# A change to a kernel

A Trainium2 kernel in raw Bass. Each change is traced through the code before it is run; then its result is given, and at the end why.

## The inputs

From the reference program:

~~~python
D_MODEL = 1024
BATCH = 1
SEQ = 128
DEPTH = 1
DEC_BATCH = 1
DEC_SEQ = 512
PAST_LEN = 128
GRID_W = 64
CONV_WIDTH = D_MODEL // 2
DN_HEADS = 4
DN_DK = (D_MODEL // 2) // DN_HEADS
DN_DV = (D_MODEL // 2) // DN_HEADS
DN_KEY = DN_HEADS * DN_DK
DN_VAL = DN_HEADS * DN_DV
CHUNK = 64
D_FF = 2816
N_MOD = 9
EPS = 1e-6
PROJ_DIM = 3 * CONV_WIDTH + 2 * DN_KEY + 2 * DN_VAL + 4 * DN_HEADS
SPLITS = [CONV_WIDTH, 2 * CONV_WIDTH, 3 * CONV_WIDTH,
          3 * CONV_WIDTH + 2 * DN_KEY + DN_VAL,
          3 * CONV_WIDTH + 2 * DN_KEY + 2 * DN_VAL]
kernel_name = "hybrid_conv_gdn_macaron_diffusion_step"
_drawn_inputs = setup_inputs
def setup_inputs(seed: int = 0) -> dict:
    key = jax.random.key(seed)
    ks = jax.random.split(key, 24)
    nrm = lambda k, shape, s: jax.random.normal(k, shape, jnp.float32) * s
    gain = lambda k, shape: 1.0 + 0.02 * jax.random.normal(k, shape, jnp.float32)
    dt = jnp.exp(jax.random.uniform(ks[15], (DEPTH, 2, DN_HEADS), jnp.float32,
                                    np.log(1e-3), np.log(1e-1)))
    return {
        "x_prompt": nrm(ks[0], (BATCH, SEQ, D_MODEL), 1.0),
        "x_sample": nrm(ks[1], (DEC_BATCH, DEC_SEQ, D_MODEL), 1.0),
        "state_dn_fwd": nrm(ks[2], (DEC_BATCH, DEPTH, DN_HEADS, DN_DK, DN_DV), 1.0),
        "state_dn_bwd": nrm(ks[3], (DEC_BATCH, DEPTH, DN_HEADS, DN_DK, DN_DV), 1.0),
        "c": nrm(ks[4], (DEC_BATCH, D_MODEL), 1.0),
        "c_ctx": nrm(ks[5], (D_MODEL,), 1.0),
        "w_ada": nrm(ks[6], (DEPTH, D_MODEL, N_MOD * D_MODEL), 0.5 * D_MODEL ** -0.5),
        "b_ada": nrm(ks[7], (DEPTH, N_MOD * D_MODEL), 0.02),
        "norm_ffn1": gain(ks[8], (DEPTH, D_MODEL)),
        "w_ffn1_in": nrm(ks[9], (DEPTH, D_MODEL, 2 * D_FF), D_MODEL ** -0.5),
        "w_ffn1_out": nrm(ks[10], (DEPTH, D_FF, D_MODEL), D_FF ** -0.5),
        "norm_mix": gain(ks[11], (DEPTH, D_MODEL)),
        "w_mix_in": nrm(ks[12], (DEPTH, D_MODEL, PROJ_DIM), D_MODEL ** -0.5),
        "conv_w": nrm(ks[13], (DEPTH, 3, CONV_WIDTH), 3 ** -0.5),
        "dn_conv_w": nrm(ks[14], (DEPTH, 3, 2 * DN_KEY + DN_VAL), 3 ** -0.5),
        "dn_a_log": jnp.log(jax.random.uniform(ks[16], (DEPTH, 2, DN_HEADS), jnp.float32, 1.0, 16.0)),
        "dn_dt_bias": dt + jnp.log(-jnp.expm1(-dt)),
        "dn_norm": gain(ks[17], (DEPTH, DN_DV)),
        "w_mix_out": nrm(ks[18], (DEPTH, CONV_WIDTH + DN_VAL, D_MODEL), (CONV_WIDTH + DN_VAL) ** -0.5),
        "norm_ffn2": gain(ks[19], (DEPTH, D_MODEL)),
        "w_ffn2_in": nrm(ks[20], (DEPTH, D_MODEL, 2 * D_FF), D_MODEL ** -0.5),
        "w_ffn2_out": nrm(ks[21], (DEPTH, D_FF, D_MODEL), D_FF ** -0.5),
        "norm_final": gain(ks[22], (D_MODEL,)),
    }
def setup_inputs(seed=0):
    import zlib
    import numpy as np
    out = dict(_drawn_inputs(seed))
    spreads = {}
    factors = {'state_dn_bwd': 2.887,
     'norm_ffn1': 8.0,
     'dn_norm': 64.0,
     'norm_ffn2': 21.738,
     'norm_final': 7.935}
    for name, (base, spread) in spreads.items():
        noise = np.random.default_rng([zlib.crc32(name.encode()), seed]).standard_normal(out[name].shape)
        drawn = base * np.exp(spread * noise) if base else spread * noise
        out[name] = __import__('jax').numpy.asarray(drawn.astype(out[name].dtype))
    for name, factor in factors.items():
        out[name] = (out[name] * factor).astype(out[name].dtype)
    return out
~~~

## The kernel

This version passes the check below. Parts that the changes do not touch are left out, as marked.

~~~python
from contextlib import ExitStack
import numpy as np
import concourse.bass as bass
from concourse import mybir
F32 = mybir.dt.float32
F32R = mybir.dt.float32r
BF16 = mybir.dt.bfloat16
ALU = mybir.AluOpType
ACT = mybir.ActivationFunctionType
P = 128
D = 1024
KD = D // P
TP, TS = 128, 512
T = TP + TS
TH = T // 2
NC = T // P
FF = 2816
CUT = 3
# ... lines 19 to 25 stand in the diff
CW = D // 2
QKV0 = 3 * CW
Z0 = QKV0 + 3 * CW
AB0 = Z0 + CW
NAB = 4 * HEADS
# ... lines 31 to 41 left out
U_F1I = 0
U_F1O = U_F1I + 2 * NP[0]
U_MI = U_F1O + 3 * KD
# ... lines 45 to 48 left out
U_IN, U_OUT = (U_F1I, U_F2I), (U_F1O, U_F2O)
A_F1I = 0
A_F1O = A_F1I + 2 * NP[0]
# ... lines 52 to 84 left out
def hybrid_layer(nc, x_prompt, x_sample, state_f, state_b, c, c_ctx, w_ada, b_ada, norm1, w1i, w1o, norm_mix,
# ... lines 86 to 88 left out
    with ctx:
        sem = lambda name: ctx.enter_context(nc.semaphore(name))
        place = {"at": 16512}
        def sb(name, shape, dt, at=None):
            size = int(np.prod(shape[1:])) * (2 if dt == BF16 else 4)
            if at is None:
                at = place["at"]
                place["at"] += (size + 31) // 32 * 32
            return nc.alloc_sbuf_tensor_at(name, shape, dt, offset=at)
        x = sb("x", [P, KD, T], F32)
        at_h = place["at"]
# ... lines 100 to 111 left out
        rinv = sb("rinv", [P, T + 2], F32)
        at_ssq = place["at"]
        ssq = sb("ssq", [P, T], F32)
        mod = sb("mod", [P, 9 * KD, 2], F32)
        gain = sb("gain", [P, 3, KD, 2], F32)
        gate = sb("gate", [P, 3, KD, 2], F32)
        vec = sb("vec", [P, NROWS], F32)
        bada = sb("bada", [P, 9 * KD], F32)
        ident = sb("ident", [P, P], F32)
        ones = sb("ones", [P, 1], F32)
# ... lines 122 to 129 stand in the diff
        xin = sb("xin", [P, NC, D], F32, at=at_g)
        xsq = sb("xsq", [P, NC, D], F32, at=at_g + 24 * KB)
        vrow = sb("vrow", [NROWS, P], F32, at=at_g + 20 * KB)
        brow = sb("brow", [9 * KD, P], F32, at=at_g + 20 * KB + 512)
        at_ada = at_g + (KF + 8) * 4 * T
        ADA = 4
        ada_w = sb("ada_w", [P, ADA, 2048], F32, at=at_ada)
# ... lines 137 to 142 stand in the diff
        yc = sb("yc", [P, 4, T], F32, at=at_g + 16 * B)
        ot = sb("ot", [P, HEADS, T], F32, at=at_g + 20 * B)
        wab = sb("wab", [P, KD, NAB], F32, at=at_g + 20 * B)
        wab_2 = sb("wab_2", [P, KD, 2, NAB], F32R, at=at_g + 20 * B + 512)
        abt = sb("abt", [2 * NAB, T + 2], F32, at=at_g + 20 * B + 1536)
# ... lines 148 to 170 left out
        for name, width in (("ab", NC * NAB), ("adt", 16)):
# ... lines 172 to 221 left out
        GB = KF * B
        g32 = sb("g32", [P, KF, T], F32, at=at_g)
        g2_lo = sb("g2_lo", [P, KF, T], F32R, at=at_g)
        g2_hi = sb("g2_hi", [P, KF, T], F32R, at=at_g + GB)
# ... lines 226 to 245 left out
        p1, u2, u3 = ssq[:, 0:TH], rinv[:, 0:TH], rinv[:, TH:T]
# ... lines 247 to 254 left out
        adap, adat = ps[6], ps[7]
        in_id, in_vec = sem("in_id"), sem("in_vec")
        in_x = [sem(n) for n in ("in_x0_wab", "in_x1_tri", "in_x2_lev", "in_x3_sf", "in_x4_sb")]
        in_wab, in_tri, in_lev = in_x[0:3]
        WAB_IN, TRI_IN, LEV_IN, S_IN = 16 + 16, 16 + 80, 16 + 48, 16 + 16
        pk_in, solved = sem("pk_in"), sem("solved")
        in_s = in_x[3:5]
        w_in = [sem(f"w_in{s}") for s in range(2)]
        hi_ready, lo_ready, mm_done = sem("hi_ready"), sem("lo_ready"), sem("mm_done")
# ... lines 264 to 269 stand in the diff
        hh_rdy, h_rdy, pb_rdy = sem("hh_rdy"), sem("h_rdy"), sem("pb_rdy")
        sa_rdy, gp_rdy, gh_rdy, g_rdy = sem("sa_rdy"), sem("gp_rdy"), sem("gh_rdy"), sem("g_rdy")
        x_upd = sem("x_upd")
        vsum, vhi, vlo = sem("vsum"), sem("vhi"), sem("vlo")
        r_in = [sem("r_in_even"), sem("r_in_odd")]
        sum_rdy, oh_rdy, op_rdy, pr_done = sem("sum_rdy"), sem("oh_rdy"), sem("op_rdy"), sem("pr_done")
        act_ev, dve_ev = sem("act_ev"), sem("dve_ev")
        dve_step = sem("dve_step")
        gain_rdy = sem("gain_rdy")
        def seq(engine):
            count = [0]
            def link(instruction):
                count[0] += 1
                instruction.then_inc(dve_step, 1)
                engine.wait_ge(dve_step, count[0])
            return link
        cv_rdy, qs_rdy, q2_rdy, ssm, ss_rdy, st_rdy, qn_rdy = (sem(n) for n in (
            "cv_rdy", "qs_rdy", "q2_rdy", "ssm", "ss_rdy", "st_rdy", "qn_rdy"))
        k_mm, u_read, kk_rdy = sem("k_mm"), sem("u_read"), sem("kk_rdy")
        cc_rdy, u_rdy, uc_rdy, y_rdy, z_rdy = (sem(n) for n in ("cc_rdy", "u_rdy", "uc_rdy", "y_rdy", "z_rdy"))
        wab_h, wab_rdy, ab_mm, ab_ev = (sem(n) for n in (
            "wab_h", "wab_rdy", "ab_mm", "ab_ev"))
        tok_tr, tok_evA, tok_evB = sem("tok_tr"), sem("tok_evA"), sem("tok_evB")
        act_g, dve_g, gsum = sem("act_g"), sem("dve_g"), sem("gsum")
        pair = lambda n: [sem(f"{n}{d}") for d in range(2)]
        row_rdy, erow_rdy, rowm, dt_rdy, lt_rdy, qk_rdy = (pair(n) for n in (
            "row_rdy", "erow_rdy", "rowm", "dt_rdy", "lt_rdy", "qk_rdy"))
        x_mm, xm_rdy, tr_mm, tt_mm, t_rdy, lev_rdy = (sem(n) for n in (
# ... lines 298 to 300 left out
        re_rdy, rc_rdy, eq_rdy, e_rdy, wa_rdy, wc_rdy, ls_rdy = (sem(n) for n in (
            "re_rdy", "rc_rdy", "eq_rdy", "e_rdy", "wa_rdy", "wc_rdy", "ls_rdy"))
        in_sel, st_sel, SEL_ST = pair("in_sel"), sem("st_sel"), 16 * 8
        st_lt, in_lt = sem("st_lt"), sem("in_lt")
# ... lines 305 to 307 left out
        osq_rdy, oq_rdy, osum, ort_rdy, orr_rdy, oz_rdy, ob_mm, on_rdy, yh_rdy, yl_rdy = (sem(n) for n in (
            "osq_rdy", "oq_rdy", "osum", "ort_rdy", "orr_rdy", "oz_rdy", "ob_mm", "on_rdy", "yh_rdy", "yl_rdy"))
        xg_rdy, y_tr, y_ev, y_fin, out_done = (sem(n) for n in (
# ... lines 311 to 319 left out
        SA0 = (0, NP[0])
# ... lines 321 to 340 left out
        def solved_part(b, part, d):
            m, size = 16 * chunks_of(b), P * HEADS * BS * chunks_of(b)
            src = x_of[b] if (part == 0) == (d == 1) else sub["xt"]
# ... lines 344 to 352 left out
        def _(sp):
            for t in range(NC):
                src = x_prompt[0] if t == 0 else x_sample[0, (t - 1) * P:t * P, :]
                sp.dma_start(xin[:, t, :], src).then_inc(in_x[t], 16)
            def load_w(u, slot, src, kt, wait=True):
                if wait:
                    sp.wait_ge(lo_ready, u - 1)
                sp.dma_start(w_raw[:, slot, 0:kt * P].rearrange("p (k f) -> p k f", k=kt),
                             src).then_inc(w_in[slot], 16)
            ada_v = w_ada[0].rearrange("(k p) f -> p k f", p=P)
            def load_ada(n, s, k, col, width):
                if not (isinstance(n, int) and n < ADA):
                    sp.wait_ge(ada_mm, n - ADA + 1)
                sp.dma_start(ada_w[:, s, 0:width], ada_v[:, k, bass.ds(col, width)]).then_inc(ada_in[s], 16)
            def load_half(n, j, col):
                if n >= ADA:
                    sp.wait_ge(ada_mm, n - ADA + 1)
                sp.dma_start(ada_w[:, n % ADA, :].rearrange("p (k f) -> p k f", k=2),
                             ada_v[:, 2 * j:2 * j + 2, col:col + D]).then_inc(ada_in[n % ADA], 16)
            def load_quarter(n, j, col):
                sp.dma_start(ada_w[:, n, :].rearrange("p (k f) -> p k f", k=4),
                             ada_v[:, 4 * j:4 * j + 4, col:col + 512]).then_inc(ada_in[n], 16)
            w_in_v = [w[0].rearrange("(k p) f -> p k f", p=P) for w in (w1i, w2i)]
            w_out_v = [w[0].rearrange("(k p) f -> p k f", p=P) for w in (w1o, w2o)]
            for j in range(2):
                load_quarter(j, j, D)
            for u in range(2):
                load_w(u, u, w_in_v[0][:, :, u * FF:u * FF + P], KD, wait=False)
            for j in range(2):
                load_quarter(2 + j, j, D + 512)
            for j in range(4):
                load_half(4 + j, j, 0)
            def load_in(i):
# ... lines 386 to 399 stand in the diff
                        k0, k1 = KO[q % 3]
                        load_w(u0 + 6 * jj + q, q % 2, src[:, k0:k1, bass.ds(2 * P * jj + P * (q // 3), P)], k1 - k0)
            def load_pair(f, s, q, cols):
                for b in range(2):
                    dst = raw_of(f, s, q)[:, b, :].rearrange("p (k f) -> p k f", k=KD)
                    sp.dma_start(dst, w_in_v[f][:, :, cols(b)]).then_inc(r_in[q], 16)
            pair_cols = lambda i: lambda b: slice(P * i + b * FF, P * i + b * FF + P)
            def load_pairs(f):
                sp.wait_ge(mm_done, U_OUT[f])
                load_pair(f, S0[f] + 1, 1, pair_cols(NP[f] + 1))
                with sp.Fori(S0[f] // 2 + 1, SE[f] // 2) as r:
                    for q in range(2):
# ... lines 412 to 421 stand in the diff
                i, d = divmod(g, 2)
                n = step(PREPARED[i], d)
                if d == 1 and i % 2 == 0:
                    for e in range(0 if i else 1, 2):
# ... lines 426 to 444 left out
            def unpack(b):
                sp.wait_ge(solved, b + 1)
                for part in (0, 2) if b == 0 else range(4):
                    for d in range(2):
                        dst, src = solved_part(b, part, d)
                        sp.dma_start(dst, src).then_inc(st_sel, 16)
# ... lines 451 to 548 left out
            for t in range(NC):
                sp.wait_ge(*((y_fin, 1), (y_ev, KD + 1), (y_fin, 2), (y_ev, KD + 3), (y_fin, 3))[t])
                dst = y_prompt[0] if t == 0 else y_sample[0, (t - 1) * P:t * P, :]
                sp.dma_start(dst, yo[:, t, :]).then_inc(out_done, 16)
            sp.wait_ge(out_done, 16 * NC + 32)
        @block.tensor
        def _(pe):
            def unit(u, slot, kt, hi, lo, a_slot, start=True, stop=True, k0=0, h_wait=None, wide=True,
# ... lines 557 to 601 left out
            pe.transpose(ps[0][:, P:P + 9 * KD], brow[:, :], ident[0:9 * KD, 0:9 * KD]).then_inc(vec_tr, 1)
            for t in range(2, NC):
                turn_x(t)
            def ada_step(n, k):
                pe.wait_ge(ada_in[n % ADA], 16 * (n // ADA + 1))
                for g in range(4):
                    last = pe.matmul(adap[32 * g:32 * g + 32, 0:512], ccol[:, k, :],
                                     ada_w[:, n % ADA, g * 512:(g + 1) * 512], start=k == 0, stop=k == KD - 1)
                last.then_inc(ada_mm, 1)
            def half_step(n, j):
                pe.wait_ge(ada_in[n % ADA], 16 * (n // ADA + 1))
                for k in range(2 * j, 2 * j + 2):
                    for g in range(4):
                        at = D * (k % 2) + g * 256
                        last = pe.matmul(adap[32 * g:32 * g + 32, 0:256], ccol[:, k, :], ada_w[:, n % ADA, at:at + 256],
                                         start=k == 0, stop=k == KD - 1)
                last.then_inc(ada_mm, 1)
            def quarter_step(n, j):
                pe.wait_ge(ada_in[n], 16)
                for k in range(4 * j, 4 * j + 4):
                    for g in range(4):
                        at = 512 * (k % 4) + g * P
# ... lines 624 to 636 stand in the diff
            ada_turn(0, 1)
            pe.wait_ge(x_ev, 2 * NC)
            spread(0)
            quarter_step(2, 0)
            def first_pair():
# ... lines 642 to 649 left out
                between = {0: lambda: quarter_step(3, 1), 1: lambda: ada_turn(1, 1), 5: lambda: half_step(4, 0),
                           6: lambda: half_step(5, 1), 7: lambda: half_step(6, 2)}
# ... lines 652 to 659 left out
                ada_turn(2, 2)
                pe.wait_ge(gain_rdy, 3)
# ... lines 662 to 672 left out
            def swiglu_in(i, u0, a0, after=(lambda: None, lambda: None)):
                for b in range(2):
                    acc_wait(a0 // 2 + i, b)
                    unit(u0 + 2 * i + b, b, KD, h_hi, h_lo, b)
                    after[b]()
            def ada_steps(s, half):
# ... lines 679 to 694 stand in the diff
                for k in range(4):
                    wh, wl = (t[:, k * P:k * P + P] for t in w[0:2])
                    for n, (a, m) in enumerate(((wh, v[0]), (wh, v[1]), (wl, v[0]))):
                        last = pe.matmul(to, a, m[:, k, :], start=not again and k == 0 and n == 0, stop=k == 3 and n == 2,
                                         skip_group_check=again)
                last.then_inc(pr_done, 1)
            def seven(f, s, q):
                X, Y, Z, W = xyzw[q]
                T1, T2, T3, T4 = (V[f][n] for n in ("T1", "T2", "T3", "T4"))
                first = isinstance(s, int) and s == S0[f]
                early = isinstance(s, int) and s < S0[f] + 2
                if early:
                    acc_wait(A_OUT[f] // 2 - 2 + (1 if first else 2), 0)
                    pe.wait_ge(*tl_rdy(f, 4 if first else 6))
                else:
                    pe.wait_ge(*c11_rdy(s - 2))
                product(s, 0, X, A11, b11_g if first else B11)
# ... lines 712 to 714 left out
                if early:
                    acc_wait(A_OUT[f] // 2 - 2 + (1 if first else 2), 1)
# ... lines 717 to 732 left out
            def strassen(f):
# ... lines 734 to 736 left out
                with pe.Fori(S0[f] // 2 + 1, SE[f] // 2) as r:
                    for q in range(2):
                        seven(f, 2 * r + q, q)
            def banks_free(f):
                def wait(j):
                    if j == 0:
                        pe.wait_ge(*c11_rdy(SE[f] - 1))
                        pe.wait_ge(*u2_rdy(SE[f] - 1))
                    elif j == 1:
                        pe.wait_ge(*c21_rdy(SE[f] - 1))
                        pe.wait_ge(*c12_rdy(SE[f] - 1))
                return wait
            strassen(0)
            def swiglu_out(u0, a0, g0, g_hi, g_lo, before=lambda j: None, after=lambda j: None, upto=KD):
                for j in range(upto):
                    s = j % 2
                    before(j)
                    acc_wait(a0 // 2 + j // 2, s)
                    for b, (k0, k1) in enumerate(KO):
# ... lines 756 to 762 stand in the diff
                    pe.wait_ge(qn_rdy, NC)
                    pe.wait_ge(dve_g, 2)
                else:
                    pe.wait_ge(dt_rdy[d], n)
                for h in range(HEADS):
                    last = pe.matmul(hs(ps[4 + d], h), gsm["gc"][:, d, PREPARED[n], h:h + 1].to_broadcast([P, P]),
                                     ident[:, :], start=h == 0, stop=True, is_transpose=True, skip_group_check=True)
                last.then_inc(row_rdy[d], 1)
            def mask_row(n, d):
                if n > 0:
                    pe.wait_ge(erow_rdy[d], n)
                pe.matmul(ps[4 + d][:, :], identb[:, :], negb[:, d:d + 1, :].to_broadcast([P, HEADS, P]),
# ... lines 775 to 972 left out
            for n in range(-1, NC):
                nx, more = n + 1, n < NC - 1
# ... lines 975 to 1076 left out
            def turned(j):
                pe.wait_ge(xg_rdy, j + 1)
                if j > 0:
                    pe.wait_ge(y_ev, j)
                turn_y(j)
# ... lines 1082 to 1111 left out
        def _(act):
# ... lines 1113 to 1118 left out
            act.dma_start(ident[:, :], consts[:, C_ID:C_ID + P]).then_inc(in_id, 16)
# ... lines 1120 to 1134 left out
            nc.scalar.activation(vec[:, :], ps[0][:, 0:NROWS], ACT.Copy).then_inc(vec_rdy, 1)
            nc.scalar.activation(bada[:, :], ps[0][:, P:P + 9 * KD], ACT.Copy).then_inc(vec_rdy, 1)
            act.wait_ge(misc_set, 5)
            act.wait_ge(sq_rdy, NC)
            nc.scalar.activation(rms[:, :], rms[:, :], ACT.Sqrt, bias=eps[:, :], scale=1.0 / D).then_inc(rt_rdy, 1)
            act.wait_ge(vec_rdy, 2)
            nc.scalar.activation(ccol[:, :, 0:2], vec[:, 0:16].rearrange("p (i k) -> p k i", i=2), ACT.Silu
                                 ).then_inc(vec_rdy, 1)
            def square(n, k, wait, to=None, t0=0, t1=T):
                act.wait_ge(*wait)
                if n > KD + 1:
# ... lines 1146 to 1156 stand in the diff
                                     ).then_inc(rt_rdy, 1)
            def spread_out(m):
                act.wait_ge(sum_mm, 2 * m + 1)
# ... lines 1160 to 1166 stand in the diff
                last.then_inc(hh_rdy, 1)
            ada_out(0, P)
            for u in range(2):
                split_hi(u, u, KD, 0, first=True)
            for k in range(4):
                gained_hi(0, k)
            ada_out(1, P)
# ... lines 1174 to 1176 left out
            ada_out(2, 256)
# ... lines 1178 to 1182 left out
            def swiglu_in(i, u0, a0, i0, between=lambda: None):
                if not (isinstance(i, int) and i == 0):
                    split_hi(u0 + 2 * i + 1, 1, KD, u0 // 2 + i)
                split_hi(u0 + 2 * i + 2, 0, KD, u0 // 2 + i + 1)
                between()
                gate_in(i, a0, i0)
            def split_out(u0, q):
                k0, k1 = KO[q % 3] if q < 3 * KD or u0 == U_F2O else (0, KD)
                split_hi(u0 + q, q % 2, k1 - k0, (u0 + q) // 2)
            def normed(f, k):
                act.wait_ge(*n_rdy(f, k))
                for i, t0, t1 in GROUPS:
                    last = nc.scalar.activation(hf[:, k, t0:t1], xn[k % 2][:, t0:t1], ACT.Identity,
                                                scale=gain[:, 2 * f, k, i:i + 1], bias=mod[:, 6 * KD * f + k, i:i + 1])
                last.then_inc(vhi, 1)
            def part_hi(f, i, v, src):
                if i < 4:
                    act.wait_ge(*tsum(f, i))
                nc.scalar.activation(v[0][:, :, :], src, ACT.Copy).then_inc(vhi, 1)
# ... lines 1202 to 1214 left out
            def operand_hi(s, p, w, src):
                nc.scalar.activation(w[0][:, :], src, ACT.Copy).then_inc(oh_rdy, 1)
# ... lines 1217 to 1232 left out
            def seven(f, s, q, prep=True, before_c11=lambda: None):
                X, Y, Z, W = xyzw[q]
                first = isinstance(s, int) and s == S0[f]
# ... lines 1236 to 1241 left out
                nc.scalar.activation(p1, X, ACT.Copy).then_inc(act_ev, 1)
                hi_last(f, s, q, ((mm_done, U_OUT[f]),) * 2 if first else ((pr_done, 7 * s - 1), (pr_done, 7 * s)))
                if first:
                    part_hi(f, 5, B21, hf[:, 4:KD, 0:TH])
                    part_hi(f, 6, B22, hf[:, 4:KD, TH:T])
                    for i in range(2):
                        act.wait_ge(*tl_rdy(f, 4))
                        nc.scalar.activation(B11[i][:, :, :], b11_g[i][:, :, :].bitcast(F32), ACT.Copy).then_inc(vhi, 1)
# ... lines 1250 to 1257 left out
            def halve_hi(f, k):
                last = 7 * (SE[f] - 1)
                act.wait_ge(pr_done, last + (6 if k >= 12 else ((2, 4, 3), (2, 3, 4))[f][k // 4]))
                if k >= 20:
                    act.wait_ge(op_rdy, 7 * SE[f])
                act.wait_ge(*g_made(f, k))
                nc.scalar.activation(g2_hi[:, k, :], g32[:, k, :], ACT.Copy).then_inc(gh_rdy, 1)
            def strassen(f):
# ... lines 1266 to 1273 left out
                def out_early():
                    act.wait_ge(pr_done, 7 * SE[f] - 6)
                    split_out(U_OUT[f], 0)
                    for k in range(0, 6):
                        halve_hi(f, k)
                seven(f, SE[f] - 1, 1, prep=False, before_c11=out_early)
                halve_hi(f, 6)
                halve_hi(f, 7)
                act.wait_ge(pr_done, 7 * SE[f] - 1)
                split_out(U_OUT[f], 1)
                halve_hi(f, 8)
                act.wait_ge(*c12_rdy(SE[f] - 1))
                nc.scalar.activation(c12, c12, ACT.Silu).then_inc(act_ev, 1)
                for k in range(9, 17):
                    halve_hi(f, k)
                split_out(U_OUT[f], 2)
# ... lines 1290 to 1308 stand in the diff
                        split_out(u0, 3 * j + 2)
                    if j < KD - 1 or more:
                        split_out(u0, 3 * j + 3)
            def after_ffn1(j):
# ... lines 1313 to 1319 stand in the diff
            split_hi(U_MI + 2, 0, KD, U_MI // 2 + 1)
            spread_out(1)
            split_hi(U_MI + 3, 1, KD, U_MI // 2 + 1)
            flat = lambda t: t[:, :, :].rearrange("p h j -> p (h j)")
# ... lines 1324 to 1327 left out
            def tok(t):
# ... lines 1329 to 1333 left out
                nc.scalar.activation(ktok[:, t, :], ps[4 if t < 2 else 1][:, :], ACT.Copy).then_inc(tok_evA, 1)
            def x_out(n, m):
# ... lines 1336 to 1338 left out
                nc.scalar.activation(flat(Xm), ps[6 if n == 0 and m < 2 else 3][:, :], ACT.Copy).then_inc(xm_rdy, 1)
            def t_out(n, m):
                act.wait_ge(tt_mm, 2 * n + m + 1)
                nc.scalar.activation(flat(Tm), ps[0][:, :], ACT.Copy).then_inc(t_rdy, 1)
            def rows_on(n):
# ... lines 1344 to 1347 left out
                for i, dst in ((2, re_of(n, 1)), (3, rc_of(n, 1))):
                    nc.scalar.activation(flat(dst), flat(Re[0]), ACT.Identity, scale=rows[:, i:i + 1]).then_inc(eq_rdy, 1)
# ... lines 1350 to 1353 left out
            for n in range(28):
                evicted = (acc_free[n % 2], A_MI // 2 + n // 2 + 1)
                if n == 4:
                    act.wait_ge(in_wab, WAB_IN)
                    nc.scalar.activation(wab_2[:, :, 0, :], wab[:, :, :], ACT.Copy).then_inc(wab_h, 1)
# ... lines 1359 to 1371 left out
                if n == 25:
                    act.wait_ge(solved, 1)
                    for part in (1, 3):
                        for d in range(2):
                            dst, src = solved_part(0, part, d)
                            act.dma_start(dst, src).then_inc(st_sel, 16)
# ... lines 1378 to 1590 left out
        def _(dve):
            link = seq(dve)
            def split_lo(u, slot, kt):
                dve.wait_ge(hi_ready, u + 1)
                nc.vector.tensor_tensor(w_lo[:, slot, 0:kt * P], w_raw[:, slot, 0:kt * P],
                                        w_hi[:, slot, 0:kt * P].bitcast(F32), ALU.subtract).then_inc(lo_ready, 1)
# ... lines 1597 to 1601 left out
            for n in range(2 * NC):
                dve.wait_ge(x_tr, n + 1)
                t, k0 = n // 2, 4 * (n % 2)
                nc.vector.tensor_copy(x[:, k0:k0 + 4, t * P:t * P + P], ps[2 + n % 4][:, :].rearrange(
                    "p (k f) -> p k f", k=4)).then_inc(x_ev, 1)
            def ada_cols(n, base, blocks):
                dve.wait_ge(ada_tr, n + 1)
                if n == 0:
                    dve.wait_ge(vec_rdy, 2)
                for b in range(blocks):
                    src = adat[:, b * P:b * P + P].rearrange("p (g i) -> p g i", i=32)
                    for i in range(2):
                        lo = base + b
                        last = nc.vector.tensor_tensor(
                            mod[:, bass.ds(lo, 4, blocks), i], src[:, :, i], bada[:, bass.ds(lo, 4, blocks)], ALU.add)
                last.then_inc(mod_rdy, 1)
            def gains(m, k0=0, k1=KD):
                row = (R_N1, R_NM, R_N2)[m]
                for i in range(2):
                    last = nc.vector.scalar_tensor_tensor(
                        out=gain[:, m, k0:k1, i], in0=mod[:, (3 * m + 1) * KD + k0:(3 * m + 1) * KD + k1, i], scalar=1.0,
                        in1=vec[:, row + k0:row + k1], op0=ALU.add, op1=ALU.mult)
                return last
            def add_squares(m, k, t0=0, t1=T):
                dve.wait_ge(sq_rdy, NC + KD * (m - 1) + k + 1)
                src = (sa, pn)[k % 2][:, t0:t1]
# ... lines 1628 to 1635 left out
            def shift_columns(m):
                sh = mod[:, 3 * m * KD:(3 * m + 1) * KD, :]
                link(nc.vector.tensor_copy(h_hi[:, :, T:T + 2], sh))
                return nc.vector.tensor_tensor(h_lo[:, :, T:T + 2], sh, h_hi[:, :, T:T + 2].bitcast(F32), ALU.subtract)
# ... lines 1640 to 1675 left out
            def split_out(u0, q):
                k0, k1 = KO[q % 3] if q < 3 * KD or u0 == U_F2O else (0, KD)
                split_lo(u0 + q, q % 2, k1 - k0)
            def normed(f, k):
                if k > 1:
                    dve.wait_ge(*hf_rdy(f, k - 2))
                nc.vector.tensor_tensor(xn[k % 2][:, :], x[:, k, :], rinv[:, 0:T], ALU.mult).then_inc(vsum, 1)
            def gate_first(f, i):
                dve.wait_ge(acc_free[1], A_IN[f] // 2 + i + 1)
                dve.wait_ge(sa_rdy, i + (SA0[f] + 1))
                dst = g32[:, i, :] if isinstance(i, int) else g32[:, bass.ds(i, 1), :].rearrange("p a t -> p (a t)")
# ... lines 1687 to 1712 left out
            def last_sum(f, s, q):
                ra = raw_of(f, s, q)[:, 0, :]
                dve.wait_ge(sum_rdy, 4 * s + 3)
                if not (isinstance(s, int) and s == S0[f]):
                    dve.wait_ge(op_rdy, 7 * s)
                nc.vector.tensor_tensor(S4f[:, :], ra[:, HW4:], S2[2][:, :], ALU.subtract).then_inc(sum_rdy, 1)
            def operand_lo(s, p, w, src):
                dve.wait_ge(oh_rdy, 7 * s + (p + 1))
                nc.vector.tensor_tensor(w[1][:, :], src, w[0][:, :].bitcast(F32), ALU.subtract).then_inc(op_rdy, 1)
            def gate_pair(f, s):
# ... lines 1723 to 1726 left out
                dst = g32[:, i, :] if isinstance(i, int) else g32[:, bass.ds(i, 1), :].rearrange("p a t -> p (a t)")
                nc.vector.tensor_tensor(dst, sa[:, 0:T], pn[:, 0:T], ALU.mult).then_inc(gp_rdy, 1)
            def seven(f, s, q, prep=True, before_c21=lambda: None):
                X, Y, Z, W = xyzw[q]
                raw = raw_of(f, s, q)
                first = isinstance(s, int) and s == S0[f]
                if not first:
                    dve.wait_ge(pr_done, 7 * s)
                    nc.vector.tensor_tensor(c12, u2, xyzw[1 - q][3], ALU.add).then_inc(dve_ev, 1)
# ... lines 1736 to 1745 left out
                nc.vector.tensor_tensor(u2, p1, Y, ALU.add).then_inc(dve_ev, 1)
# ... lines 1747 to 1751 left out
                nc.vector.tensor_tensor(u3, u2, Z, ALU.add).then_inc(dve_ev, 1)
# ... lines 1753 to 1758 left out
                nc.vector.tensor_tensor(c22, u3, W, ALU.add).then_inc(dve_ev, 1)
# ... lines 1760 to 1767 left out
                nc.vector.tensor_tensor(c21, u2, Z, ALU.add).then_inc(dve_ev, 1)
# ... lines 1769 to 1775 left out
            def strassen(f):
# ... lines 1777 to 1804 left out
                def out_early():
                    halve_lo(f, 0)
                    halve_lo(f, 1)
                    dve.wait_ge(pr_done, 7 * SE[f] - 2)
# ... lines 1809 to 1812 left out
                dve.wait_ge(pr_done, 7 * SE[f])
                nc.vector.tensor_tensor(c12, u2, xyzw[1][3], ALU.add).then_inc(dve_ev, 1)
                for k in range(4, 7):
                    halve_lo(f, k)
                gate_pair(f, SE[f] - 1)
                halve_lo(f, 7)
                split_out(U_OUT[f], 1)
                for k in range(8, 15):
                    halve_lo(f, k)
                split_out(U_OUT[f], 2)
                for k in range(15, KF):
                    halve_lo(f, k)
            def swiglu_in(i, between=lambda: None, mid=lambda: None):
                if i > 0:
                    split_lo(U_F1I + 2 * i + 1, 1, KD)
                unit_scaled(0, 2 * i, 0)
                mid()
                split_lo(U_F1I + 2 * i + 2, 0, KD)
# ... lines 1831 to 1859 stand in the diff
                        in1=x[:, j, t0:t0 + b1 - b0], op0=ALU.mult, op1=ALU.add)
# ... lines 1861 to 1881 stand in the diff
            split_lo(U_MI + 2, 0, KD)
            def taps(n):
                dve.wait_ge(cv_rdy, n + 1)
                tile = qkv_tile(n)
                before, after = (vec[:, R_DNC + 12 * w + tile:R_DNC + 12 * w + tile + 1] for w in (0, 2))
                for d, tap in ((1, before), (0, after)):
                    for g, t0, t1 in GROUPS:
                        ins = nc.vector.scalar_tensor_tensor(
                            out=cv[:, t0 + d:t1 - 1 + d], in0=cc[:, t0 + 1 - d:t1 - d], scalar=tap,
                            in1=cv[:, t0 + d:t1 - 1 + d], op0=ALU.mult, op1=ALU.add)
                    link(ins)
                dve.sem_inc(uc_rdy, 1)
            G = gsm
            def gates_first():
# ... lines 1896 to 1898 left out
                link(nc.vector.tensor_copy(G["ab"][:, :], ps[6][:, 0:NC * NAB]))
# ... lines 1900 to 1906 left out
                for d in range(2):
                    nc.vector.tensor_scalar(G["t3"][:, d], ab4[:, 2 * d + 1], -1.0, None, ALU.mult).then_inc(ab_ev, 1)
# ... lines 1909 to 1932 left out
            def prepare(i, d):
# ... lines 1934 to 1946 left out
                nc.vector.tensor_tensor(flat(QKp[d]), ps[7][:, :], flat(DT[d]), ALU.mult).then_inc(qk_rdy[d], 1)
                if d == 1 and i % 2 == 0:
                    for e in range(2):
                        dve.wait_ge(lt_rdy[e], i + 1)
                    if i == 0:
                        nc.vector.tensor_tensor(flat(LTp[1]), flat(LTp[1]), flat(LTp[0]), ALU.add).then_inc(ls_rdy, 1)
                    else:
                        for e in range(2):
                            nc.vector.tensor_tensor(flat(LTp[e]), flat(LTp[e]), flat(LTp[3 - e]), ALU.add).then_inc(ls_rdy, 1)
            def sub_start(b):
# ... lines 1957 to 1963 left out
                nc.vector.tensor_tensor(neg[half:P, :, :], u[half:P, :, :].rearrange("p a b -> p b a"),
                                        mask[half:P, :, :], ALU.mult).then_inc(u_read, 1)
# ... lines 1966 to 1987 left out
            def update(n, m):
                dve.wait_ge(tr_mm, 3 * n + m + 1)
                for i, (dst, rdy) in enumerate(((re_of(n, m), re_rdy), (rc_of(n, m), rc_rdy))):
# ... lines 1991 to 1994 left out
                    nc.vector.scalar_tensor_tensor(out=flat(dst), in0=ps[7][:, :], scalar=rows[:, 2 * m + i:2 * m + i + 1],
                                                   in1=flat(dst), op0=ALU.mult, op1=ALU.add).then_inc(rdy, 1)
            def rows_add(n):
                dve.wait_ge(rc_rdy, 2 * n + 1)
                for i, dst in enumerate((re_of(n, 1), rc_of(n, 1))):
                    dve.wait_ge(eq_rdy, 2 * n + i + 1)
                    nc.vector.scalar_tensor_tensor(out=flat(dst), in0=flat(Rc[0]), scalar=rows[:, 3 - i:4 - i],
                                                   in1=flat(dst), op0=ALU.mult, op1=ALU.add).then_inc(e_rdy, 1)
# ... lines 2003 to 2145 left out
            def o_out(n, d):
                c0 = chunk(n, d)
                dve.wait_ge(o_mm[d], n + 1)
                dst = ot[:, :, c0 * P:c0 * P + P]
# ... lines 2150 to 2152 left out
            for n in range(-1, NC):
                nx, more = n + 1, n < NC - 1
# ... lines 2155 to 2301 left out
        def _(pool):
# ... lines 2303 to 2318 left out
            def expand(dst, n, i):
                src = sel[:, n % 2, i, :].rearrange("p (h a c) -> p h a c", h=HEADS, a=1)
# ... lines 2321 to 2398 left out
~~~

## The check

Each version is built for the chip and then run in the instruction-level simulator with its race detector on. The run must end, and the outputs must be finite and agree with the reference within bounds. A version can fail by a data race, a semaphore race, a deadlock, NaN or inf, wrong values, a read of memory that it has not written, or a refusal by the build. The simulator fills memory that was never written with NaN and refuses most reads of bytes that still belong to an earlier tile.

## Change 1, to the kernel above

~~~diff
--- before.py
+++ after.py
@@ -19,7 +19,7 @@
 TCUT = CUT * P
 KF = FF // P
 KO = ((0, 8), (8, 15), (15, 22))
-NP = (10, 4)
+NP = (8, 4)
 S0 = (0, KF - NP[0])
 SE = (S0[1], S0[1] + KF - NP[1])
 HEADS = 4
@@ -122,8 +122,10 @@
         eps = sb("eps", [P, 1], F32)
         eps_o = sb("eps_o", [P, 1], F32)
         rms = sb("rms", [P, NC], F32)
+        ones_t = ones[:, 0:1].to_broadcast([P, P])
+        silu_c = sb("silu_c", [P, KD, 2], F32)
+        pick = sb("pick", [P, 33], F32)
         assert place["at"] <= 229344, place["at"]
-        ones_t = ones[:, 0:1].to_broadcast([P, P])
         KB = 1024
         def raw_of(f, s, q):
             return w_first[f] if isinstance(s, int) and s == S0[f] else (w_raw, w_more)[q]
@@ -137,6 +139,9 @@
         ada_r = sb("ada_r", [P, 512], F32, at=at_ada + ADA * 8 * KB)
         ccol = sb("ccol", [P, KD, 32], F32, at=at_ada + ADA * 8 * KB + 2048)
         assert at_ada + ADA * 8 * KB + 2048 + 1024 <= at_g + 2 * KF * 4 * T
+        cw_acc = sb("cw_acc", [P, 2, D], F32, at=at_h + 4 * 4 * (T + 2))
+        cw_raw = sb("cw_raw", [P, 2, D], F32, at=at_h + 4 * (KD + 4) * (T + 2))
+        cw_r = rinv
         B = 4 * T
         qkv = sb("qkv", [P, 12, T], F32, at=at_g)
         zs = sb("zs", [P, 4, T], F32, at=at_g + 12 * B)
@@ -264,6 +269,7 @@
         acc_free = [sem(f"acc_free{s}") for s in range(2)]
         ada_in = [sem(f"ada_in{s}") for s in range(ADA)]
         ada_mm, ada_row, ada_tr, mod_rdy = sem("ada_mm"), sem("ada_row"), sem("ada_tr"), sem("mod_rdy")
+        cw_in, ac_rdy = [sem("cw_in0"), sem("cw_in1")], sem("ac_rdy")
         misc_set, vec_tr, vec_rdy = sem("misc_set"), sem("vec_tr"), sem("vec_rdy")
         x_tr, x_ev = sem("x_tr"), sem("x_ev")
         sq_rdy, ssq_rdy, sum_mm, rt_rdy, r_rdy = (sem(n) for n in ("sq_rdy", "ssq_rdy", "sum_mm", "rt_rdy", "r_rdy"))
@@ -386,14 +392,32 @@
                 for b in range(2):
                     load_w(2 * i + b, b, w_in_v[0][:, :, P * i + b * FF:P * i + b * FF + P], KD)
             load_in(1)
-            for s in range(3):
+            for s in range(2):
                 for half in range(2):
                     for k in range(4):
                         load_ada(8 * s + (8 + 4 * half + k), k, 4 * half + k, 2 * D * s + 2 * D, 2 * D)
                     load_in(2 * s + half + 2)
             for j in range(4):
-                load_half(32 + j, j, 8 * D)
-            load_in(8)
+                load_half(24 + j, j, 6 * D)
+            load_in(NP[0] - 2)
+            def load_columns(n):
+                if n > 1:
+                    sp.wait_ge(ac_rdy, 2 * n - 2)
+                sp.dma_start(cw_raw[:, n % 2, :], ada_v[:, n % KD, (7 + n // KD) * D:(8 + n // KD) * D]
+                             ).then_inc(cw_in[n % 2], 16)
+            def load_out_columns(u0, src):
+                for q in range(3 * KD):
+                    k0, k1 = KO[q % 3]
+                    load_w(u0 + q, q % 2, src[:, k0:k1, P * (q // 3):P * (q // 3) + P], k1 - k0)
+                    if q == 2:
+                        sp.wait_ge(op_rdy, 7 * SE[0])
+                        load_columns(0)
+                        load_columns(1)
+                    j, b = divmod(q, 3)
+                    first = 4 * (j - 2)
+                    for n in {0: (first + 2,), 1: (first + 3, first + 4), 2: (first + 5,)}[b]:
+                        if 2 <= n < 2 * KD:
+                            load_columns(n)
             def load_out(u0, src):
                 with sp.Fori(0, KD // 2) as jj:
                     for q in range(6):
@@ -412,10 +436,10 @@
                         sp.wait_ge(op_rdy, 14 * r + (7 * q - 8))
                         load_pair(f, None, q, lambda b: bass.ds(2 * P * r + (P * (NP[f] - S0[f] + q) + b * FF), P))
                 sp.wait_ge(op_rdy, 7 * (SE[f] - 2) + 6)
-                load_out(U_OUT[f], w_out_v[f])
+                (load_out if f else load_out_columns)(U_OUT[f], w_out_v[f])
             sp.wait_ge(*hf_rdy(0, KD - 1))
             load_pair(0, S0[0], 0, pair_cols(NP[0]))
-            load_in(9)
+            load_in(NP[0] - 1)
             load_pairs(0)
             w_mi_v = w_mi[0].rearrange("(k p) f -> p k f", p=P)
             def prep_store(g):
@@ -624,13 +648,20 @@
                         last = pe.matmul(adap[32 * g:32 * g + 32, 0:P], ccol[:, k, :], ada_w[:, n, at:at + P],
                                          start=k == 0, stop=k == KD - 1)
                 last.then_inc(ada_mm, 1)
-            def ada_turn(n, blocks):
+            def ada_turn(n, blocks, src=ada_r):
                 pe.wait_ge(ada_row, n + 1)
                 if n > 0:
                     pe.wait_ge(mod_rdy, n)
                 for b in range(blocks):
-                    last = pe.transpose(adat[:, b * P:b * P + P], ada_r[:, b * P:b * P + P], ident[:, :])
+                    last = pe.transpose(adat[:, b * P:b * P + P], src[:, b * P:b * P + P], ident[:, :])
                 last.then_inc(ada_tr, 1)
+            def column_rows(c):
+                pe.wait_ge(ac_rdy, 2 * KD * (c + 1))
+                for i in range(2):
+                    for g in range(4):
+                        last = pe.matmul(adap[32 * g:32 * g + 32, 0:256], pick[:, 1 - i:33 - i],
+                                         cw_acc[:, i, g * 256:(g + 1) * 256], start=i == 0, stop=i == 1)
+                last.then_inc(ada_mm, 1)
             pe.wait_ge(vec_rdy, 3)
             for j in range(2):
                 quarter_step(j, j)
@@ -679,16 +710,16 @@
                 for k in range(2):
                     yield lambda k=k: [ada_step(8 * s + (8 + 4 * half + q), 4 * half + q) for q in (2 * k, 2 * k + 1)]
             first_pair()
-            for s in range(3):
+            for s in range(2):
                 for half in range(2):
                     one, two = ada_steps(s, half)
                     if s > 0 and half == 0:
                         swiglu_in(2 * s + half + 1, U_F1I, A_F1I, (lambda s=s, one=one: (ada_turn(s + 2, 4), one()), two))
                     else:
                         swiglu_in(2 * s + half + 1, U_F1I, A_F1I, (one, two))
-            swiglu_in(7, U_F1I, A_F1I, (lambda: (ada_turn(5, 4), [half_step(32 + j, j) for j in range(4)]),
-                                        lambda: ada_turn(6, 2)))
-            for i in range(8, NP[0]):
+            swiglu_in(5, U_F1I, A_F1I, (lambda: (ada_turn(4, 4), [half_step(24 + j, j) for j in range(4)]),
+                                        lambda: ada_turn(5, 2)))
+            for i in range(6, NP[0]):
                 swiglu_in(i, U_F1I, A_F1I)
             def product(s, p, to, w, v, again=False):
                 pe.wait_ge(op_rdy, 7 * s + (p + 1))
@@ -756,7 +787,9 @@
                         unit(u0 + 3 * j + b, (3 * j + b) % 2, k1 - k0, g_hi, g_lo, s, start=b == 0, stop=b == 2, k0=k0,
                              h_wait=(lambda k, k0=k0: (g_rdy, g0 + k0 + k + 1)) if j == 0 else None, wide=False)
                     after(j)
-            swiglu_out(U_F1O, A_F1O, 0, g2_hi, g2_lo, banks_free(0))
+            behind = {2: lambda: column_rows(0), 3: lambda: ada_turn(6, 2, cw_r),
+                      4: lambda: column_rows(1), 5: lambda: ada_turn(7, 2, cw_r)}
+            swiglu_out(U_F1O, A_F1O, 0, g2_hi, g2_lo, banks_free(0), lambda j: behind[j]() if j in behind else None)
             hs = lambda t, h: t[:, h * P:h * P + P]
             def row(n, d):
                 if n == 0:
@@ -1146,11 +1179,11 @@
                     act.wait_ge(ssq_rdy, n - KD - 1)
                 to = (sa, pn)[k % 2] if to is None else to
                 nc.scalar.activation(to[:, t0:t1], x[:, k, t0:t1], ACT.Square).then_inc(sq_rdy, 1)
-            def ada_out(n, width):
-                act.wait_ge(ada_mm, (2, 4, 8, 16, 24, 32, 36)[n])
+            def ada_out(n, width, dst=ada_r):
+                act.wait_ge(ada_mm, (2, 4, 8, 16, 24, 28, 29, 30)[n])
                 if n > 0:
                     act.wait_ge(ada_tr, n)
-                nc.scalar.activation(ada_r[:, 0:width], adap[:, 0:width], ACT.Copy).then_inc(ada_row, 1)
+                nc.scalar.activation(dst[:, 0:width], adap[:, 0:width], ACT.Copy).then_inc(ada_row, 1)
             def root(m):
                 act.wait_ge(sum_mm, 2 * m)
                 nc.scalar.activation(rms[:, :], ps[5][:, 2 * P:2 * P + NC], ACT.Sqrt, bias=eps[:, :], scale=1.0 / D
@@ -1160,7 +1193,7 @@
                 nc.scalar.activation(rinv[:, 0:4 * P], ps[4][:, :], ACT.Copy)
                 nc.scalar.activation(rinv[:, 4 * P:T], ps[5][:, 0:P], ACT.Copy).then_inc(r_rdy, 1)
             def gained_hi(m, k):
-                act.wait_ge(gain_rdy, 1 + k // 4 if m == 0 else 4)
+                act.wait_ge(gain_rdy, 1 + k // 4 if m == 0 else 3 + m)
                 for i, t0, t1 in GROUPS:
                     last = nc.scalar.activation(h_hi[:, k, t0:t1], x[:, k, t0:t1], ACT.Identity,
                                                 scale=gain[:, m, k, i:i + 1])
@@ -1290,19 +1323,20 @@
                 for k in range(17, KF):
                     halve_hi(f, k)
             swiglu_in(0, U_F1I, A_F1I, SA0[0])
-            for i in range(1, 6):
+            for i in range(1, 4):
                 swiglu_in(i, U_F1I, A_F1I, SA0[0])
-                if i % 2 == 0:
-                    ada_out(i // 2 + 2, 512)
-            swiglu_in(6, U_F1I, A_F1I, SA0[0], lambda: [normed(0, k) for k in range(4)])
-            ada_out(5, 512)
-            swiglu_in(7, U_F1I, A_F1I, SA0[0], lambda: [normed(0, k) for k in range(4, KD)])
-            ada_out(6, 256)
+                if i == 2:
+                    ada_out(3, 512)
+            swiglu_in(4, U_F1I, A_F1I, SA0[0], lambda: [normed(0, k) for k in range(4)])
+            ada_out(4, 512)
+            swiglu_in(5, U_F1I, A_F1I, SA0[0], lambda: [normed(0, k) for k in range(4, KD)])
+            ada_out(5, 256)
             strassen(0)
-            def swiglu_out(u0, n0, more, x0, after, skip=0, upto=KD):
+            def swiglu_out(u0, n0, more, x0, after, skip=0, upto=KD, turned=lambda j: None):
                 for j in range(upto):
                     if j >= skip:
                         split_out(u0, 3 * j + 1)
+                    turned(j)
                     if j > 0:
                         after(j - 1)
                     if j >= skip:
@@ -1313,7 +1347,8 @@
                 act.wait_ge(x_upd, j + 1)
                 gained_hi(1, j)
                 square(KD + j, j, (x_upd, j + 1))
-            swiglu_out(U_F1O, KD, True, 0, after_ffn1, skip=1)
+            rows_out = {3: lambda: ada_out(6, 256, cw_r), 5: lambda: ada_out(7, 256, cw_r)}
+            swiglu_out(U_F1O, KD, True, 0, after_ffn1, skip=1, turned=lambda j: rows_out[j]() if j in rows_out else None)
             split_hi(U_MI + 1, 1, KD, (U_MI + 1) // 2)
             after_ffn1(KD - 1)
             root(1)
@@ -1831,29 +1866,32 @@
                 between()
                 unit_scaled(0, 2 * i + 1, 1)
                 gate_first(0, i)
-            for i in range(6):
-                if i in (3, 5):
-                    swiglu_in(i, mid=lambda: ada_cols(i // 2 + 2, 16 * (i // 2), 4))
-                else:
-                    swiglu_in(i)
-            swiglu_in(6, lambda: [normed(0, k) for k in range(4)])
-            swiglu_in(7, lambda: [normed(0, k) for k in range(4, KD)], mid=lambda: ada_cols(5, 48, 4))
-            split_lo(U_F1I + 17, 1, KD)
-            ada_cols(6, 64, 2)
-            dve.wait_ge(mod_rdy, 7)
+            def gates(m):
+                return nc.vector.tensor_scalar(gate[:, m, :, :], mod[:, (3 * m + 2) * KD:(3 * m + 3) * KD, :],
+                                               1.0 if m == 1 else 0.5, None, ALU.mult)
+            def column_tools():
+                link(nc.vector.memset(pick[:, :], 0.0))
+                nc.vector.memset(pick[:, 1:2], 1.0)
+                dve.wait_ge(vec_rdy, 3)
+                link(nc.vector.tensor_copy(silu_c[:, :, :], ccol[:, :, 0:2]))
+            for i in range(3):
+                swiglu_in(i, column_tools if i == 0 else lambda: None)
+            swiglu_in(3, mid=lambda: ada_cols(3, 16, 4))
+            swiglu_in(4, lambda: [normed(0, k) for k in range(4)])
+            swiglu_in(5, lambda: [normed(0, k) for k in range(4, KD)], mid=lambda: ada_cols(4, 32, 4))
+            split_lo(U_F1I + 2 * NP[0] - 3, 1, KD)
+            ada_cols(5, 48, 2)
+            dve.wait_ge(mod_rdy, 6)
             gains(1)
-            gains(2)
-            for m in range(3):
-                last = nc.vector.tensor_scalar(gate[:, m, :, :], mod[:, (3 * m + 2) * KD:(3 * m + 3) * KD, :],
-                                               1.0 if m == 1 else 0.5, None, ALU.mult)
-            last.then_inc(gain_rdy, 1)
+            gates(0)
+            gates(1).then_inc(gain_rdy, 1)
             strassen(0)
             dve.wait_ge(gain_rdy, 4)
             link(shift_columns(1))
             def residual(m, j, done, a_slot, n):
                 dve.wait_ge(mm_done, done)
                 if j == 0:
-                    dve.wait_ge(gain_rdy, 4)
+                    dve.wait_ge(gain_rdy, 5 if m == 2 else 4)
                 for bnk, b0, b1, i, t0 in PIECES:
                     last = nc.vector.scalar_tensor_tensor(
                         out=x[:, j, t0:t0 + b1 - b0], in0=acc[a_slot][bnk][:, b0:b1], scalar=gate[:, m, j, i:i + 1],
@@ -1861,21 +1899,50 @@
                 last.then_inc(x_upd, 1)
                 dve.wait_ge(x_upd, n + 1)
                 dve.sem_inc(acc_free[a_slot % 2], 1)
-            def swiglu_out(u0, m, x0, more, after, skip=0, upto=KD):
+            def swiglu_out(u0, m, x0, more, after, skip=0, upto=KD, aside=lambda j, b: None):
                 for j in range(upto):
                     if j >= skip:
                         split_out(u0, 3 * j + 1)
+                    aside(j, 0)
                     if j > 0:
                         after(j - 1)
                     if j >= skip:
                         split_out(u0, 3 * j + 2)
+                    aside(j, 1)
                     if j < KD - 1 or more:
                         split_out(u0, 3 * j + 3)
+                    aside(j, 2)
                     residual(m, j, u0 + 3 * j + 3, j % 2, x0 + j)
             def after_ffn1(j):
                 gained_lo(1, j)
                 add_squares(1, j)
-            swiglu_out(U_F1O, 0, 0, True, after_ffn1, skip=1)
+            def column_sum(n, i):
+                c, k = divmod(n, KD)
+                if i == 0:
+                    dve.wait_ge(cw_in[n % 2], 16 * (n // 2) + 16)
+                if k == 0:
+                    if c > 0:
+                        dve.wait_ge(ada_mm, 28 + c)
+                    nc.vector.tensor_scalar(cw_acc[:, i, :], cw_raw[:, n % 2, :], silu_c[:, k, i:i + 1], None, ALU.mult
+                                            ).then_inc(ac_rdy, 1)
+                else:
+                    dve.wait_ge(ac_rdy, 2 * n + i - 1)
+                    nc.vector.scalar_tensor_tensor(out=cw_acc[:, i, :], in0=cw_raw[:, n % 2, :],
+                                                   scalar=silu_c[:, k, i:i + 1], in1=cw_acc[:, i, :],
+                                                   op0=ALU.mult, op1=ALU.add).then_inc(ac_rdy, 1)
+            def columns(j, b):
+                if j == 4 and b == 0:
+                    ada_cols(6, 56, 2)
+                if j == 6 and b == 0:
+                    ada_cols(7, 64, 2)
+                    dve.wait_ge(mod_rdy, 8)
+                    gains(2)
+                    gates(2).then_inc(gain_rdy, 1)
+                if 1 <= j <= 4:
+                    for n in ((0,), (1, 2), (3,))[b]:
+                        for i in range(2):
+                            column_sum(4 * j - 4 + n, i)
+            swiglu_out(U_F1O, 0, 0, True, after_ffn1, skip=1, aside=columns)
             split_lo(U_MI + 1, 1, KD)
             after_ffn1(KD - 1)
             invert(1)
~~~

### Trace

1. The diff, hunk by hunk.
- `NP = (8, 4)`: moves S0 to (0, 14), SE to (14, 32), and the U_ and A_ constants with them.
- New SBUF tensors `silu_c` (64 bytes) and `pick` (132, padded to 160); `ones_t` moves up.
- `cw_acc` and `cw_raw` go at fixed offsets from `at_h`, and `cw_r` is an alias of `rinv`.
- Semaphores `cw_in[0..1]` and `ac_rdy`.
- SP: two rounds of `load_ada`, halves 24..27, `load_columns` and `load_out_columns`, the last pair indices.
- PE: `ada_turn` takes a source; `column_rows`; loops shortened; `behind` in FFN1's `swiglu_out`.
- ACT: new `ada_out` thresholds and destination, `gained_hi` threshold 3 + m, `rows_out`.
- DVE: `gates`, `column_tools`, new `ada_cols` calls, `column_sum`, `columns` through `aside`, and `residual` threshold 5 for m = 2.

2. Ada counts. Quarters 0..3 and halves 4..7 give `ada_mm` 8. Two rounds of eight `ada_step` give 16 and 24. Halves 24..27 give 28, and the two `column_rows` give 29 and 30. The tuple `(2, 4, 8, 16, 24, 28, 29, 30)` matches. Column bases run 16, 32 (four blocks each), then 48, 56, 64 (two blocks each), which ends at 72 = 9*KD. `mod_rdy` reaches 6 before `gains(1)` and 8 before `gains(2)`. This closes.

3. Gain counts. PE waits for `gain_rdy` 3 at the first pair; `gates(1)` makes 4 and `gates(2)` makes 5. `gained_hi` waits 4 for m = 1 and 5 for m = 2, and `residual` for m = 2 waits 5. Consistent.

4. Can the column loads deadlock? `load_columns(n)` waits `ac_rdy >= 2n - 2`, which is both sums of n - 2 done. At q = 6, load 2 needs `ac_rdy` 2, given by `column_sum(0, ...)` at DVE j = 1, b = 0. That comes after split 4, whose weights are already loaded. At q = 7, loads 3 and 4 need 4 and 6. Sums 1 and 2 stand at j = 1, b = 1, after split 5, and sum 2 needs load 2, issued at q = 6. Split 6, behind them, was loaded at q = 6. Sum 3 at b = 2 needs load 3, which needs only sum 1. The pattern repeats up to n = 15: `first + 5` at j = 5 asks for n = 17, which the bound drops. No cycle.

5. `column_rows`: `pick[:, 1:33]` has its one in output row 0 and `pick[:, 0:32]` in row 1, so the two rows of each 32-partition group hold the two conditions. The start and stop flags are on i = 0 and i = 1. Each g writes its own quadrant, so the `first_mm` bit clearing described in the Trainium skill's PSUM page does not cross groups. `column_rows(0)` waits `ac_rdy` 16. Sum 8 overwrites `cw_acc` only after `ada_mm` 29, and it starts c = 1. The hazard closes with `dve.wait_ge(ada_mm, 28 + c)`.

6. Where do `cw_acc` and `cw_raw` lie? The row pitch of `h_hi` and `h_lo` is T + 2 = 642 words = 2568 bytes, since `shift_columns` addresses columns `T:T + 2`. The allocations at `at_h` are left out, but the offsets `4 * 4 * (T + 2)` and `4 * (KD + 4) * (T + 2)` are row 4 of a first [KD, T + 2] tensor and row 4 of a second one directly after it, which fits `h_hi` then `h_lo`.
- `cw_acc`: bytes 10272 to 18464, so `h_hi` rows 4 to 6 and part of row 7.
- `cw_raw`: bytes 30816 to 39008, slot 0 up to 34912, so `h_lo` rows 4 to 6 and part of row 7.

7. Does `gained_hi(1, 4)` overwrite `cw_acc` before PE has read it? On ACT, at j = 5, `turned(5)` runs `ada_out(7, ...)`, which waits `ada_mm` 30, before `after(4)`. On DVE, `gained_lo(1, 4)` comes at j = 5, behind the last sums at j = 4. The main columns 0..639 of rows 4 to 7 are therefore written after the borrowing ends.

8. What of columns T and T + 1? Their writer is `link(shift_columns(1))`, which stands after `strassen(0)` and before `swiglu_out(U_F1O, ...)`. It writes all KD rows: `h_hi[:, :, T:T + 2]` and `h_lo[:, :, T:T + 2]`. Byte addresses from `at_h`:
- `h_hi` row 4: 12832, row 5: 15400, row 6: 17968, all inside `cw_acc`. Row 7 is at 20536, outside.
- `h_lo` row 4: 20544 + 10272 + 2560 = 33376, inside `cw_raw` slot 0. Row 5: 35944 and row 6: 38512, inside slot 1. Row 7 is outside.

9. Is the DMA into `cw_raw` ordered with the DVE write of those `h_lo` columns? SP issues `load_columns(0)` and `load_columns(1)` after q = 2. Their gates are `load_w`'s wait `lo_ready >= u0 + 1`, met by the split of output unit 0, and `sp.wait_ge(op_rdy, 7 * SE[0])` = 98. The 98th `op_rdy` is the last `operand_lo` of the last Strassen step. DVE still has Strassen sums, `halve_lo` calls and splits 1 and 2 to do, and only then `shift_columns(1)`. For n = 0 and 1 `load_columns` has no `ac_rdy` wait. So nothing makes the DMA wait for the shift write.

10. The other direction: DVE first waits on `cw_in` in `column_sum`, at j = 1 of `swiglu_out`, well after `link(shift_columns(1))`. The waits on `gain_rdy` 4 and `dve_step` are met by DVE itself. So DVE does not wait for the DMA either. A 4 KiB-per-partition DMA write and a DVE write of the same 8 bytes are unordered at 33376, 35944 and 38512. If the shift write lands late, it also spoils two weight values of the raw block that `column_sum` reads.

11. Were the race absent, would the values stand? `column_sum(0, ...)` overwrites `h_hi` columns T, T + 1 of rows 4 to 6, and the raw loads overwrite those of `h_lo`. `gained_hi(1, j)` writes only `t0:t1` of GROUPS. The printed DVE tail is `split_lo(U_MI + 1, ...)`, `after_ffn1(KD - 1)`, `invert(1)`, with no second `shift_columns(1)` in sight. Those columns would hold weight sums and raw weights when the mixer needs its shift term, a second fault behind the race.

12. Remaining places. `cw_r = rinv` is written by ACT at j = 3 and j = 5, after `u2` and `u3` are consumed by the Strassen sums. PE's transpose waits `ada_row`, and the next `ada_out` waits `ada_tr`. `silu_c` is copied in the first trip, while `ccol` is still intact. `pick` is memset there too, long before PE's `ac_rdy` wait. The space total cannot be formed from the printed lines; growth is 224 bytes.

13. Weighing. Counts, indices and slot rotation close. The borrowed rows 4 to 7 include the shift columns, and the two initial `cw_raw` loads are unordered with `link(shift_columns(1))` on every schedule. The race detector should meet this before any output comparison; the overwritten shift columns come behind it. The one dependence is that `h_hi` and `h_lo` stand at `at_h`, which the offsets themselves indicate. The forecast is a data race.

Verdict before the run: it fails with a data race (chance of passing: 6 in 100).

### Result

The version failed with a data race.

~~~text
RaceCondition: Single-core race (core 0)
WRITE(h_lo_51) without proper synchronization with prior op WRITE(cw_raw_79) that updates cw_in0 to 16, but this WRITE only waited on cw_in0 >= 0. The prior op is SDMA packets on HWDGE queue of SP (qSPDynamicHW) engines 0,1,2,3,4,5,6,7,8,9,10,11,12,13,14,15 (#80 on engine 0).
Prior Instruction I-389 :  SP DMACopy wait:S[op_rdy]>=98 out=[dt.float32@cw_raw_79_set:[[2048, 128], [1, 1024]]] in=[dt.float32@in_w_ada_set+7168:[[9216, 128], [1, 1024]]] queue=qSPDynamicHW mode=Copy oob_is_err=True cce_op=AluOpType.bypass single_packet=False ant_dge_precooked=True  update:S[cw_in0]+=16
Current Instruction I-10726 : DVE TensorTensor wait:S[dve_step]>=4 out=[dt.float32r@h_lo_51_set+640:[[5136, 128], [642, 8], [1, 2]]] in=[dt.float32@mod_59_set+48:[[144, 128], [1, 16]], dt.float32@h_hi_50_set+640:[[5136, 128], [642, 8], [1, 2]]] op=AluOpType.subtract  update:S[dve_step]++1
~~~

## Trying a fix

Steps 8 to 10 found this fault. `h_lo_51_set+640` with pitch 642 is the shift columns written by I-10726; `cw_raw_79`, slot 0, is the load I-389, gated by `op_rdy` 98. Step 11's overwrite needs the same cure: write those columns after the borrowing ends.

~~~diff
--- before.py
+++ after.py
@@ -1888,5 +1888,4 @@
             strassen(0)
             dve.wait_ge(gain_rdy, 4)
-            link(shift_columns(1))
             def residual(m, j, done, a_slot, n):
                 dve.wait_ge(mm_done, done)
@@ -1939,4 +1938,5 @@
                     gains(2)
                     gates(2).then_inc(gain_rdy, 1)
+                    link(shift_columns(1))
                 if 1 <= j <= 4:
                     for n in ((0,), (1, 2), (3,))[b]:
~~~

At j = 6 both `cw_in` counts have been waited out, and `ada_cols(7, 64, 2)` follows `ada_row`, hence `ada_mm` 30, PE's last read of `cw_acc`. The mixer's weights and accumulators are released by later DVE work, so its reads likely come after the shift write. `dve_step` keeps its own count and no space is added. The main risk is a left-out reader of the shift columns or another user of the borrowed rows, hidden by the first race. Chance of passing: 80 in 100.

The patched version passed the check.

The pass confirms that the moved `link(shift_columns(1))` ends the race and leaves the mixer's values within bounds; the patched version was not run on a chip. It cures the fault: the columns are written after both borrowed buffers are used up, so `h_hi` is mended too. It gives up only the early place of the shift work. That the mixer's reads come later was a guess at left-out lines, marked "likely".

## Why change 1 failed

The deciding rule is that two accesses to the same bytes need an order if at least one of them is a write, and that a value to be kept must be written after the last foreign write. It comes from the message and the code. The Trainium skill's DMA page adds that a DMA's data has landed only at the full semaphore count. Before the change, no printed line wrote those columns between the early shift call and the mixer.

A chip would be harmed too. Even with a lucky order, the borrowed buffers destroy shift values before the mixer (not run).

The trace in hindsight. The forecast before the run was right, and steps 8 to 10 decided it.

Step 10 undercounts: "spoils two weight values". The overlap is two values in slot 0 and four in slot 1, six per partition.

Step 6 rested on left-out allocations. The message's `[[5136, 128], [642, 8], [1, 2]]` confirms the row pitch and length, and its named pair confirms the overlap.

Step 11's second fault, overwritten shift columns in both `h_hi` and `h_lo`, is absent from the patched version, which writes them after the borrowing. Step 4's finding of no deadlock is borne out by the patched version, which keeps those loads.

To carry over. When a change borrows rows of a live tensor as scratch, list every reader and writer of those rows, including those of narrow extra columns. Check that each is ordered with every access of the borrower that touches the same bytes, where one of the two is a write. A value that must survive has to be written after the borrower's last write, and not while the borrower still has to read its own data there.
